# A change to a kernel

A Trainium2 kernel in raw Bass. Each change is traced through the code before it is run; then its result is given, and at the end why.

## The inputs

From the reference program:

~~~python
D_MODEL = 1024
BATCH = 1
SEQ = 512
DEPTH = 2
DEC_BATCH = 8
DEC_SEQ = 16
PAST_LEN = 256
CHUNK = 64
N_HEADS = 8
HEAD_DIM = 64
ATT_W = N_HEADS * HEAD_DIM
IDX_HEADS = 4
IDX_DIM = 64
TOPK_MAX = 256
CONV_W = 512
CONV_K = 3
D_FF = 2816
Q_BLOCK = 64
ROPE_THETA = 10000.0
EPS = 1e-6
NEG = -1e30
IDX_SCALE = (IDX_DIM ** -0.5) * (IDX_HEADS ** -0.5)
IN_SIZES = (ATT_W, ATT_W, ATT_W, IDX_HEADS * IDX_DIM, IDX_DIM, IDX_HEADS, CONV_W, CONV_W, CONV_W, 2 * D_MODEL)
W_IN_COLS = sum(IN_SIZES)
kernel_name = 'dsa_shortconv_macaron_stream_step'
_drawn_inputs = setup_inputs
def setup_inputs(seed: int = 0) -> dict:
    key = jax.random.key(seed)
    ks = jax.random.split(key, 20)
    f = jnp.float32
    def w(k, shape, fan_in):
        return jax.random.normal(k, shape, f) * (fan_in ** -0.5)
    def gain(k, shape):
        return 1.0 + 0.01 * jax.random.normal(k, shape, f)
    return {
        'x_prompt': jax.random.normal(ks[0], (BATCH, SEQ, D_MODEL), f),
        'x_sample': jax.random.normal(ks[1], (DEC_BATCH, DEC_SEQ, D_MODEL), f),
        'cache_k': jax.random.normal(ks[2], (DEPTH, DEC_BATCH, PAST_LEN, N_HEADS, HEAD_DIM), f),
        'cache_v': jax.random.normal(ks[3], (DEPTH, DEC_BATCH, PAST_LEN, N_HEADS, HEAD_DIM), f),
        'cache_kidx': jax.random.normal(ks[4], (DEPTH, DEC_BATCH, PAST_LEN, IDX_DIM), f),
        'state_conv': jax.random.normal(ks[5], (DEPTH, DEC_BATCH, CONV_K - 1, CONV_W), f),
        'ffn1_norm': gain(ks[6], (DEPTH, D_MODEL)),
        'ffn1_up': w(ks[7], (DEPTH, D_MODEL, 2 * D_FF), D_MODEL),
        'ffn1_down': w(ks[8], (DEPTH, D_FF, D_MODEL), D_FF),
        'mix_norm': gain(ks[9], (DEPTH, D_MODEL)),
        'w_in': w(ks[10], (DEPTH, D_MODEL, W_IN_COLS), D_MODEL),
        'conv_w': w(ks[11], (DEPTH, CONV_K, CONV_W), CONV_K),
        'w_branch': w(ks[12], (DEPTH, ATT_W + CONV_W, D_MODEL), ATT_W),
        'w_out': w(ks[13], (DEPTH, D_MODEL, D_MODEL), D_MODEL),
        'ffn2_norm': gain(ks[14], (DEPTH, D_MODEL)),
        'ffn2_up': w(ks[15], (DEPTH, D_MODEL, 2 * D_FF), D_MODEL),
        'ffn2_down': w(ks[16], (DEPTH, D_FF, D_MODEL), D_FF),
        'final_norm': gain(ks[17], (D_MODEL,)),
    }
def setup_inputs(seed=0):
    import zlib
    import numpy as np
    out = dict(_drawn_inputs(seed))
    spreads = {}
    factors = {'ffn1_norm': 4.025,
     'ffn2_norm': 51.784,
     'final_norm': 188.797,
     'mix_norm': 3.648,
     'cache_k': 3.185,
     'cache_v': 4.357}
    for name, (base, spread) in spreads.items():
        noise = np.random.default_rng([zlib.crc32(name.encode()), seed]).standard_normal(out[name].shape)
        drawn = base * np.exp(spread * noise) if base else spread * noise
        out[name] = __import__('jax').numpy.asarray(drawn.astype(out[name].dtype))
    for name, factor in factors.items():
        out[name] = (out[name] * factor).astype(out[name].dtype)
    return out
~~~

## The kernel

This version passes the check below. Parts that the changes do not touch are left out, as marked.

~~~python
from contextlib import ExitStack
import numpy as np
import concourse.bass as bass
from concourse import mybir
D_MODEL, SEQ, DEPTH, STREAMS, NEW, PAST = 1024, 512, 2, 8, 16, 256
HEADS, HD, ATT_W = 8, 64, 512
IDX_HEADS, CONV_W, D_FF = 4, 512, 2816
EPS = 1e-6
TOP_PROMPT = min(256, SEQ // 4)
TOP_STREAM = min(256, (PAST + NEW) // 4)
P = 128
T = SEQ + STREAMS * NEW
KEYS = PAST + NEW
HALF = T // 2
KB = D_MODEL // P
# ... lines 16 to 18 left out
AB = ATT_W // P
CB = CONV_W // P
# ... lines 21 to 28 left out
NJ = len(JOBS)
# ... lines 30 to 61 left out
PROJ = V_AT + KB // 2 + 3 * CB
PROJ_RES = 3 + 2 * AB + 1 + 3 * CB
GATE_PLAIN = 2
GATE_JOBS = KB - GATE_PLAIN
# ... lines 66 to 70 left out
GATE_AT = MIX_AT + PROJ
# ... lines 72 to 83 left out
IDX_COLS = {1: 2 * P, 2: 3 * P, 3: 4 * P, 4: PAST + P}
# ... lines 85 to 87 left out
ATT_UNITS, ITEMS = [], []
# ... lines 89 to 94 left out
NU, NI, PAIRS = len(ATT_UNITS), len(ITEMS), HEADS // 2
# ... lines 96 to 121 left out
R = mybir.dt.float32r
# ... lines 123 to 126 left out
def build(nc, wts, x_in, gains_in, cos_in, sin_in, ident_in, bmask_in, convw_in, state_in,
          kcache_in, vcache_in, kidx_in, y_out, k_out, v_out, ki_out, conv_out):
    ctx = ExitStack()
    with ctx:
# ... lines 131 to 143 left out
        g_hi, g_hi_at = new("g_hi", [P, KB, T], R)
# ... lines 145 to 158 left out
        qT = at("qT", [P, AB, T], F, mix_at)
# ... lines 160 to 188 left out
        tmp, _ = new("tmp", [P, 3, T])
# ... lines 190 to 288 left out
            def count(self, L, k):
                return L * self.per_layer + (k + self.ahead)
# ... lines 291 to 296 left out
        tile_done = Signal("tile_done", TILES)
        evacuated = Signal("evacuated", RESULTS, 2)
# ... lines 299 to 371 left out
        conv_gated = Signal("conv_gated", CB)
        tails_kept = Signal("tails_kept", CB)
        o_conv_hi = Signal("o_conv_hi", CB)
        o_conv_lo = Signal("o_conv_lo", CB)
# ... lines 376 to 394 left out
        o_kept = Signal("o_kept", NI)
        o_att_hi = Signal("o_att_hi", AB)
# ... lines 397 to 443 left out
        def _(sp):
# ... lines 445 to 457 left out
            def pair_free(L, q):
                sp.wait_ge(strip_ready["S3"].sem, strip_ready["S3"].count(L, q + 1))
                sp.wait_ge(sums_done["S4"].sem, sums_done["S4"].count(L, q + 1))
                sp.wait_ge(strip_ready["A22"].sem, strip_ready["A22"].count(L, q + 1))
# ... lines 462 to 498 left out
            for L in range(DEPTH):
                load_ffn(L, 0, FFN1_AT, 0)
                for n in range(PROJ + 3 * GATE_PLAIN):
# ... lines 502 to 505 left out
                    if n == PROJ + 2:
                        sp.wait_ge(o_kept.sem, o_kept.count(L, NI))
                        load_gate_job(L, 0)
                        sp.wait_ge(o_conv_hi.sem, o_conv_hi.count(L, CB))
# ... lines 510 to 532 left out
        def _(pool):
# ... lines 534 to 574 left out
            def gate_conv(L, ct):
                pool.wait_ge(conv_step.sem, conv_step.count(L, 5 * ct + 5))
                pool.wait_ge(evacuated.sem, evacuated.count(L, CONV_RES + 3 * ct + 3))
                nc.gpsimd.tensor_tensor(tmp[:, 2, :], tmp[:, 0, :], tmp[:, 2, :], ALU.mult).then_inc(conv_gated.sem, 1)
# ... lines 579 to 656 left out
        def _(pe):
# ... lines 658 to 927 left out
            def branch(L, i, part_):
                if part_ == 0:
                    pe.wait_ge(br_ready.sem, br_ready.count(L, i + 1))
                if i:
                    pe.wait_ge(weighed.sem, weighed.count(L, 2 * i - 1 + part_))
                else:
                    pe.wait_ge(mixed.sem, mixed.count(L, 3 * GATE_PLAIN - 2 + part_))
                for c in range(AB):
                    b = part_ * AB + c
                    w = [z[:, b // 2, b % 2 * P:(b % 2 + 1) * P] for z in (br_hi, br_lo)]
                    a = [z[:, b, :] for z in (g_hi, g_lo)]
                    for n, (u, v) in enumerate(((0, 0), (0, 1), (1, 0))):
                        for half in range(2):
                            ins = nc.tensor.matmul(y_banks(i)[part_][:, half, :], w[u], a[v][:, half * HALF:(half + 1) * HALF],
                                                   start=c == n == 0, stop=c == AB - 1 and n == 2)
# ... lines 943 to 962 left out
            def logits(L, u):
                kind, a, h = ATT_UNITS[u]
                if kind == "stream":
# ... lines 966 to 972 left out
                    for c in range(AB):
# ... lines 974 to 990 left out
            def turn(L, u):
                kind, b, _ = ATT_UNITS[u]
                if u >= 2 and ATT_UNITS[u - 2][0] == "prompt":
# ... lines 994 to 996 left out
                if kind == "stream":
# ... lines 998 to 1000 left out
                for c in range(blocks_of(u)):
                    src = strips[:, b % 2, :] if kind == "stream" and c == 2 else probs[u % 3][:, c * P:(c + 1) * P]
                    ins = nc.tensor.transpose(turn_banks[u % 2][:, c * P:(c + 1) * P], src, ident[:, :])
                ins.then_inc(turned.sem, 1)
            def weigh(L, item):
                u = ITEMS[item][-1]
                kind, a, h = ATT_UNITS[u]
                nb = blocks_of(u)
                out = out_banks[item % 2]
                if item >= 2:
                    pe.wait_ge(o_kept.sem, o_kept.count(L, item - 1))
                if kind == "stream":
                    pe.wait_ge(pT_hi.sem, pT_hi.count(L, u + 1))
                    for b in range(nb):
                        for c in range(AB):
# ... lines 1016 to 1033 left out
            def turn_rows(L, u):
                b = ATT_UNITS[u][1]
# ... lines 1036 to 1042 left out
            for L in range(DEPTH):
# ... lines 1044 to 1061 left out
                for part_ in range(2):
                    pe.wait_ge(lo_ready.sem, lo_ready.count(L, n + 1))
                    for c in range(KB // 2):
                        b = KB // 2 * part_ + c
# ... lines 1066 to 1087 left out
                for _ in range(1 + AB):
# ... lines 1089 to 1098 left out
                for step in range(NU + 3):
                    if step == 3:
                        pe.wait_ge(evacuated.sem, evacuated.count(L, m))
                    if step < NU and step in (ITEMS[ITEM_OF[step]][0],):
                        logits(L, step)
                    if 0 <= step - 5 < NU and ATT_UNITS[step - 5][0] == "stream":
# ... lines 1105 to 1116 left out
                    if 0 <= step - 2 < NU:
                        turn(L, step - 2)
                    if 0 <= step - 3 < NU and step - 3 == ITEMS[ITEM_OF[step - 3]][-1]:
# ... lines 1120 to 1122 left out
                for j in range(GATE_PLAIN):
                    for g in range(2):
                        if j == 0 and g:
                            pe.wait_ge(o_kept.sem, o_kept.count(L, NI))
                        pe.wait_ge(evacuated.sem, evacuated.count(L, GATE_RES + (2 * j + g - 1 if j else 0)))
                        pe.wait_ge(lo_ready.sem, lo_ready.count(L, GATE_AT + 3 * j + g + 1))
                        for c in range(KB):
                            ins = passes(res(g), (3 * j + g) % 2, c, h_hi[:, c, :], h_lo[:, c, :], c == 0, c == KB - 1)
                        ins.then_inc(tile_done.sem, 1)
                    pe.wait_ge(o_att_lo.sem, o_att_lo.count(L, AB))
                    pe.wait_ge(lo_ready.sem, lo_ready.count(L, GATE_AT + 3 * j + 3))
                    pe.wait_ge(mixed.sem, mixed.count(L, 3 * j))
                    for part_ in range(2):
                        for c in range(AB):
                            b = part_ * AB + c
                            ins = passes(bank[:, 2 * part_:2 * part_ + 2, 0:HALF], (3 * j + 2) % 2, b,
                                         g_hi[:, b, :], g_lo[:, b, :], c == 0, c == AB - 1)
                    ins.then_inc(tile_done.sem, 1)
                for i in range(GATE_JOBS):
                    if i == 0:
                        pe.wait_ge(evacuated.sem, evacuated.count(L, OUT_RES))
# ... lines 1144 to 1155 left out
                    gate_product(L, i, "M5", job_banks(i)[2], "S1", [z["T1"] for z in (T_hi, T_lo)], True)
# ... lines 1157 to 1159 left out
                    gate_product(L, i, "M6", job_banks(i)[1], "S2", [z["T2"] for z in (T_hi, T_lo)], False)
# ... lines 1161 to 1166 left out
                    gate_product(L, i, "M7", job_banks(i)[1], "S3", [z["T3"] for z in (T_hi, T_lo)], False)
# ... lines 1168 to 1171 left out
                    gate_product(L, i, "M4", job_banks(i)[1], "A22", [z["T4"] for z in (T_hi, T_lo)], False)
# ... lines 1173 to 1175 left out
                    gate_product(L, i, "M3", job_banks(i)[2], "S4", [z[:, 4:8, HALF:T] for z in (h_hi, h_lo)], False)
# ... lines 1177 to 1189 left out
        def _(act):
# ... lines 1191 to 1210 left out
            def closing(L, n0, m0, p, next_q=None, cols=KB * P):
                for j in range(KB):
                    more = (L, p) != (DEPTH - 1, 3) or j + 2 < KB
                    if j < KB - 1 and more and not (j == 0 and p == 2):
# ... lines 1215 to 1221 left out
                    if next_q and j == KB - 5:
                        hi_strip(*next_q, "S1")
                        hi_strip(*next_q, "A22")
                    if next_q and j == KB - 4:
                        hi_strip(*next_q, "S4", early=True)
                if more:
                    split(L, n0 + KB + 1)
                root(L, p)
            def hi_strip(L, q, name, product=None, early=False):
                k = job(q)[1]
                cols = slice(0, width(k))
                block_ = {"A11": 0, "A12": 1, "A22": 3, "S3": 2}
# ... lines 1234 to 1240 left out
                src = raw_pair[k % 2][:, block_[name], cols] if name in block_ else (S1_sum[:, cols] if name == "S1" else S2_sum(k)[:, cols])
# ... lines 1242 to 1284 left out
            def keep_first_half(L, f, p, early, late):
                _, _, c = half_block(p)
                nc.scalar.activation(b11_hi[c], early, ACT.Copy)
                nc.scalar.activation(g_sums[c][:, G_AT["T3"], :], late, ACT.Copy).then_inc(g_hi_done.sem, 1)
# ... lines 1289 to 1314 left out
            def hi_sums(L, f, name):
                act.wait_ge(T_summed.sem, T_summed.count(L, 8 * f + ("T1", "T2", "T3", "T4").index(name) + 1))
                nc.scalar.activation(T_hi[name][:, :, :], T_sum[name][:, :, :], ACT.Copy).then_inc(T_hi_done.sem, 1)
            def first_job(L, f, q, n, m):
                act.wait_ge(tile_done.sem, tile_done.count(L, n - 1))
                hi_strip(L, q, "S2")
                hi_strip(L, q, "A11")
                hi_sums(L, f, "T3")
# ... lines 1323 to 1325 left out
                hi_sums(L, f, "T4")
# ... lines 1327 to 1329 left out
                hi_strip(L, q, "S3")
# ... lines 1331 to 1334 left out
                hi_strip(L, q + 1, "S2", "M6")
# ... lines 1336 to 1339 left out
                hi_strip(L, q + 1, "S3", "M7")
                hi_strip(L, q + 1, "S1", "M5")
# ... lines 1342 to 1345 left out
                hi_strip(L, q + 1, "A22", "M4")
                keep_u_one(L, q + 1)
                hi_strip(L, q + 1, "S4", "M3")
                silus(L, q)
                hi_strip(L, q + 2, "S2", "M6")
                hi_strip(L, q + 2, "A12", "M2")
                keep_u_two(L, q + 1)
                hi_strip(L, q + 2, "S3", "M7")
                hi_strip(L, q + 2, "S1", "M5")
                m1_to_middle(L, q + 2, m)
                keep_g(L, q)
            def jobs(L, f, q, n, m):
                first_job(L, f, q, n, m)
                for k in range(2, NJ):
                    more = k + 1 < NJ
                    if k > 2 and k != FIRST_DOWN:
                        m1_to_middle(L, q + k, m)
                    if more:
                        hi_strip(L, q + k + 1, "A11", "M1")
                    hi_strip(L, q + k, "A22", "M4")
# ... lines 1366 to 1368 left out
                    if more:
                        hi_strip(L, q + k + 1, "S2", "M6")
                    hi_strip(L, q + k, "S4", "M3")
                    if is_up(k - 1):
                        silus(L, q + k - 1)
                    if more:
# ... lines 1375 to 1385 left out
                    if second_half(k - 1) and more and not is_up(k + 1):
                        keep_g_sums(L, q + k - 1)
                    if more:
                        hi_strip(L, q + k + 1, "S3", "M7")
                        hi_strip(L, q + k + 1, "S1", "M5")
# ... lines 1391 to 1394 left out
            def ffn(L, f, n0, m0):
# ... lines 1396 to 1403 left out
                hi_sums(L, f, "T1")
                hi_sums(L, f, "T2")
                if L == f == 0:
                    hi_strip(L, q, "S1")
                    hi_strip(L, q, "A22")
                    hi_strip(L, q, "S4", early=True)
                n0, m0 = n0 + 2 * PLAIN, m0 + 2 * PLAIN
                jobs(L, f, q, n0, m0)
                if f == 0:
                    act.wait_ge(strip_ready["S1"].sem, strip_ready["S1"].count(L, NJ))
                    act.wait_ge(strip_ready["S4"].sem, strip_ready["S4"].count(L, NJ))
# ... lines 1415 to 1417 left out
            def gate_strip(L, i, name):
                q = NJ + i
                product_ = {"A11": "M1", "S1": "M5", "S2": "M6", "A12": "M2", "S3": "M7", "A22": "M4", "S4": "M3"}[name]
                block_ = {"A11": 0, "A12": 1, "A22": 3, "S3": 2}
                if i:
                    act.wait_ge(product_done[product_].sem, product_done[product_].count(L, q))
                elif name in ("A11", "S2"):
                    act.wait_ge(tile_done.sem, tile_done.count(L, OUT_AT - 1))
                elif name in ("A12", "S3"):
                    act.wait_ge(tile_done.sem, tile_done.count(L, OUT_AT))
                if name[0] == "A":
                    sem, count = gate_pairs_landed(L, i)
                    act.wait_ge(sem, count)
                else:
                    act.wait_ge(sums_done[name].sem, sums_done[name].count(L, q + 1))
                src = raw_pair[i % 2][:, block_[name], :] if name in block_ else (S1_sum[:, :] if name == "S1" else gate_S2(i))
                nc.scalar.activation(strip_hi[name][:, :], src, ACT.Copy).then_inc(strip_hi_done[name].sem, 1)
            def gate_T(L, name):
                act.wait_ge(T_summed.sem, T_summed.count(L, 4 + ("T1", "T3", "T2", "T4").index(name) + 1))
                nc.scalar.activation(T_hi[name][:, :, :], T_sum[name][:, :, :], ACT.Copy).then_inc(T_hi_done.sem, 1)
# ... lines 1438 to 1482 left out
            def place_q(L, b):
                if b >= 2:
                    act.wait_ge(logits_done.sem, logits_done.count(L, 5 * (b - 2) + 1))
                for par in range(2):
                    dst = q_diag[64 * par:64 * par + 64, b % 2, :].rearrange(
                        "p (c two t) -> p c two t", c=AB, two=2)[:, :, par, :]
                    src = qT[64 * par:64 * par + 64, :, SEQ + NEW * b:SEQ + NEW * (b + 1)]
# ... lines 1490 to 1500 left out
            def take_turned(L, u):
                kind, a, h = ATT_UNITS[u]
                nb, item = blocks_of(u), ITEM_OF[u]
                src = turn_banks[u % 2][:, 0:nb * P]
                if kind == "stream":
# ... lines 1506 to 1515 left out
            def split_kq(L, pair):
# ... lines 1517 to 1519 left out
                nc.scalar.activation(q_hi[pair % 2][:, :], qT[:, pair, 0:SEQ], ACT.Copy).then_inc(kq_hi.sem, 1)
# ... lines 1521 to 1525 left out
            def take_rows(L, u):
                b = ATT_UNITS[u][1]
# ... lines 1528 to 1555 left out
            for L in range(DEPTH):
# ... lines 1557 to 1563 left out
                def swap_halves():
# ... lines 1565 to 1570 left out
                    scale = HD ** -0.5 if 3 <= turns < 3 + AB else 1.0
# ... lines 1572 to 1581 left out
                def conv_hi(ct):
                    act.wait_ge(conv_gated.sem, conv_gated.count(L, ct + 1))
                    nc.scalar.activation(g_hi[:, AB + ct, :], tmp[:, 2, :], ACT.Copy).then_inc(o_conv_hi.sem, 1)
                def conv_result(n, m, part_=None):
                    ct, what = divmod(n - CONV_AT, 3)
                    taps = ((tmp[:, 2, :], 2), (tap1[:, :], 1), (tmp[:, 1, :], 0))
                    if what == 1 and part_ != 1:
# ... lines 1589 to 1594 left out
                        if ct:
                            act.wait_ge(o_conv_lo.sem, o_conv_lo.count(L, ct))
# ... lines 1597 to 1601 left out
                    if what == 1 and part_ != 0:
# ... lines 1603 to 1605 left out
                    if what == 0 and ct and part_ != 1:
# ... lines 1607 to 1630 left out
                for what in (["rope"] * 3 + ["half", "rope"] + ["rope"] * (2 * AB - 1) + ["v"] * (KB // 2)
# ... lines 1632 to 1661 left out
                for step in range(NU + 4):
                    if 0 <= step - 4 < NU and ATT_UNITS[step - 4][0] == "stream":
                        take_rows(L, step - 4)
                    if 0 <= step - 2 < NU:
                        take_turned(L, step - 2)
                    if step < NU:
                        kind, b, _ = ATT_UNITS[step]
# ... lines 1669 to 1671 left out
                        if kind == "stream" and b + 1 < STREAMS:
# ... lines 1673 to 1679 left out
                        load_cache(L, step // 5 + 2)
                    if step - 1 in LATE_DONE:
                        split(L, CONV_AT + EARLY_CONV + LATE_DONE[step - 1] + 2)
                    if step - 2 in LATE_DONE:
                        conv_result(CONV_AT + EARLY_CONV + LATE_DONE[step - 2], CONV_RES + EARLY_CONV + LATE_DONE[step - 2], 0)
# ... lines 1685 to 1696 stand in the diff
                def open_gate(j, g):
# ... lines 1698 to 1712 stand in the diff
                gate_strip(L, 0, "S2")
                gate_B(L, 1)
                gate_B(L, 2)
                gate_strip(L, 0, "S4")
                gate_strip(L, 0, "A12")
                gate_strip(L, 0, "S3")
                branch_hi(L, 0)
                for i in range(GATE_JOBS):
                    q, more = NJ + i, i + 1 < GATE_JOBS
                    act.wait_ge(product_done["M1"].sem, product_done["M1"].count(L, q + 1))
                    if i:
                        act.wait_ge(gated.sem, gated.count(L, 2 * GATE_PLAIN + 4 * i - 1))
                    nc.scalar.activation(job_banks(i)[1], job_banks(i)[0], ACT.Copy).then_inc(m1_in_middle.sem, 1)
                    if i:
# ... lines 1727 to 1733 stand in the diff
                    act.wait_ge(product_done["M6"].sem, product_done["M6"].count(L, q + 1))
# ... lines 1735 to 1742 stand in the diff
                    else:
                        act.wait_ge(mixed.sem, mixed.count(L, 3 * GATE_PLAIN))
                    nc.scalar.activation(gate(0, early), job_banks(i)[0], ACT.Sigmoid).then_inc(gated.sem, 1)
                    if more:
                        gate_strip(L, i + 1, "A12")
# ... lines 1748 to 1753 stand in the diff
                        for j in range(4, KB - 1):
                            keep_m(L, j, "M6")
                    act.wait_ge(late_sums.sem, late_sums.count(L, 2 * i + 1))
                    nc.scalar.activation(gate(1, late), gate(1, late), ACT.Sigmoid).then_inc(gated.sem, 1)
                    act.wait_ge(product_done["M4"].sem, product_done["M4"].count(L, q + 1))
                    nc.scalar.activation(gate(1, early), job_banks(i)[1], ACT.Sigmoid).then_inc(gated.sem, 1)
                    if more:
                        gate_strip(L, i + 1, "A22")
# ... lines 1762 to 1765 left out
                    if more:
# ... lines 1767 to 1778 left out
        def _(dve):
            def leave(L, n, m, s, out, scaled_by, factor=None):
                dve.wait_ge(tile_done.sem, tile_done.count(L, n + 1))
                if factor is None:
                    ins = nc.vector.tensor_tensor(halves(out), res(s), halves(scaled_by), ALU.mult)
                else:
                    ins = nc.vector.scalar_tensor_tensor(out=halves(out), in0=res(s), scalar=factor,
                                                         in1=halves(scaled_by), op0=ALU.mult, op1=ALU.mult)
                ins.then_inc(evacuated.sem, 1)
# ... lines 1788 to 1823 left out
            def lo_weights(L, n):
                s = n % 2
                dve.wait_ge(lo_ready.sem, lo_ready.count(L, n))
                dve.wait_ge(hi_ready.sem, hi_ready.count(L, n + 1))
                nc.vector.tensor_tensor(w_lo[:, s, :], w_raw[:, s, :], w_hi[:, s, :].bitcast(F),
                                        ALU.subtract).then_inc(lo_ready.sem, 1)
            def closing(L, n0, m0, p, factor, next_q=None):
# ... lines 1831 to 1847 left out
                for j in range(KB):
# ... lines 1849 to 1851 left out
                    if last and opens_stage(L, p):
                        lo_weights(L, n0 + KB)
# ... lines 1854 to 1856 left out
                    if next_q and j == KB - 6:
                        add_strips(*next_q, "S1")
                        add_strips(*next_q, "S2")
                    if next_q and j == KB - 5:
                        add_strips(*next_q, "S3")
                        first_fourth(*next_q)
                    if next_q and j == KB - 4:
                        lo_strip(*next_q, "S1")
                        lo_strip(*next_q, "A22")
# ... lines 1866 to 1868 left out
            def add_strips(L, q, name):
# ... lines 1870 to 1873 left out
                if name == "S1":
                    sem, count = pairs_landed(L, q)
                    if q:
                        dve.wait_ge(strip_ready["S1"].sem, strip_ready["S1"].count(L, q))
                    dve.wait_ge(sem, count)
                    out, a, b, op = S1_, raw_[:, 2, cols], raw_[:, 3, cols], ALU.add
                elif name == "S2":
                    dve.wait_ge(sums_done["S1"].sem, sums_done["S1"].count(L, q + 1))
                    if q >= 2:
                        dve.wait_ge(strip_ready["S4"].sem, strip_ready["S4"].count(L, q if k == 0 else q - 1))
                    out, a, b, op = S2_, S1_, raw_[:, 0, cols], ALU.subtract
                elif name == "S3":
                    out, a, b, op = raw_[:, 2, cols], raw_[:, 0, cols], raw_[:, 2, cols], ALU.subtract
                else:
                    dve.wait_ge(strip_ready["S2"].sem, strip_ready["S2"].count(L, q + 1))
                    out, a, b, op = S2_, raw_[:, 1, cols], S2_, ALU.subtract
                nc.vector.tensor_tensor(out, a, b, op).then_inc(sums_done[name].sem, 1)
            def lo_strip(L, q, name):
# ... lines 1892 to 1894 left out
                src = {"S1": S1_sum[:, cols], "S2": S2_sum(k)[:, cols], "S4": S2_sum(k)[:, cols], "S3": raw_[:, 2, cols],
                       "A11": raw_[:, 0, cols], "A12": raw_[:, 1, cols], "A22": raw_[:, 3, cols]}[name]
# ... lines 1897 to 1958 left out
            def lo_first_half(L, f, p, early, late):
                c = half_block(p)[2]
                nc.vector.tensor_tensor(g_sums[c][:, G_AT["T1"], :], late, early, ALU.subtract)
                dve.wait_ge(g_hi_done.sem, g_hi_done.count(L, f * FB + p + 1))
                nc.vector.tensor_tensor(b11_lo[c], early, b11_hi[c].bitcast(F), ALU.subtract).then_inc(g_ready.sem, 1)
            def add_second_half(L, q):
# ... lines 1965 to 1969 left out
                t1, t2, t3, t4 = [sums[:, G_AT[t], :] for t in ("T1", "T2", "T3", "T4")]
# ... lines 1971 to 2013 left out
            def first_fourth(L, q):
                dve.wait_ge(sums_done["S2"].sem, sums_done["S2"].count(L, q + 1))
                nc.vector.tensor_tensor(S4_sum[:, :], raw_pair[0][:, 1, :], S2_sum(0),
                                        ALU.subtract).then_inc(sums_done["S4"].sem, 1)
            def first_fourth_lo(L, q):
                dve.wait_ge(strip_hi_done["S4"].sem, strip_hi_done["S4"].count(L, q + 1))
                nc.vector.tensor_tensor(strip_lo["S4"][:, :], S4_sum[:, :], strip_hi["S4"][:, :].bitcast(F),
                                        ALU.subtract).then_inc(strip_ready["S4"].sem, 1)
# ... lines 2022 to 2039 left out
                add_strips(L, q + 1, "S1")
                add_strips(L, q + 1, "S2")
                add_strips(L, q + 1, "S3")
# ... lines 2043 to 2047 left out
                add_strips(L, q + 1, "S4")
# ... lines 2049 to 2057 left out
                add_strips(L, q + 2, "S1")
                add_strips(L, q + 2, "S2")
                add_strips(L, q + 2, "S3")
                lo_strip(L, q + 2, "S2")
                lo_strip(L, q + 1, "S4")
                add_strips(L, q + 2, "S4")
# ... lines 2064 to 2069 left out
            def jobs(L, f, q, n):
                first_job(L, f, q, n)
                for k in range(2, NJ):
                    more = k + 1 < NJ
# ... lines 2074 to 2086 left out
                        add_strips(L, q + k + 1, "S1")
                        add_strips(L, q + k + 1, "S2")
                        add_strips(L, q + k + 1, "S3")
# ... lines 2090 to 2093 left out
                        add_strips(L, q + k + 1, "S4")
# ... lines 2095 to 2165 left out
                    add_strips(L, q, "S2")
# ... lines 2167 to 2194 left out
                            add_strips(L, q, "S3")
# ... lines 2196 to 2203 left out
            def gate_add_tokens(L, name):
                one, two = x[:, 0:4, :], x[:, 4:KB, :]
                early, late = slice(0, HALF), slice(HALF, T)
                if name == "T1":
                    dve.wait_ge(h_scaled_done.sem, h_scaled_done.count(L, 2 * KB))
                    dve.wait_ge(o_att_lo.sem, o_att_lo.count(L, AB))
# ... lines 2210 to 2217 left out
            def gate_lo_T(L, name):
                dve.wait_ge(T_hi_done.sem, T_hi_done.count(L, 4 + ("T1", "T2", "T3", "T4").index(name) + 1))
                nc.vector.tensor_tensor(T_lo[name][:, :, :], T_sum[name][:, :, :], T_hi[name][:, :, :].bitcast(F),
                                        ALU.subtract).then_inc(T_ready.sem, 1)
# ... lines 2222 to 2226 left out
            def gate_add(L, i, name):
                q, raw_ = NJ + i, raw_pair[i % 2]
                if name == "S1":
                    sem, count = gate_pairs_landed(L, i)
                    dve.wait_ge(sem, count)
                    dve.wait_ge(strip_ready["S1"].sem, strip_ready["S1"].count(L, q))
                    out, a, b, op = S1_sum[:, :], raw_[:, 2, :], raw_[:, 3, :], ALU.add
                elif name == "S2":
                    dve.wait_ge(sums_done["S1"].sem, sums_done["S1"].count(L, q + 1))
                    dve.wait_ge(strip_ready["S4"].sem, strip_ready["S4"].count(L, q))
                    out, a, b, op = gate_S2(i), S1_sum[:, :], raw_[:, 0, :], ALU.subtract
                elif name == "S3":
                    out, a, b, op = raw_[:, 2, :], raw_[:, 0, :], raw_[:, 2, :], ALU.subtract
                else:
                    dve.wait_ge(strip_ready["S2"].sem, strip_ready["S2"].count(L, q + 1))
                    out, a, b, op = gate_S2(i), raw_[:, 1, :], gate_S2(i), ALU.subtract
                nc.vector.tensor_tensor(out, a, b, op).then_inc(sums_done[name].sem, 1)
            def gate_lo(L, i, name):
                q, raw_ = NJ + i, raw_pair[i % 2]
                src = {"S1": S1_sum[:, :], "S2": gate_S2(i), "S4": gate_S2(i), "S3": raw_[:, 2, :],
                       "A11": raw_[:, 0, :], "A12": raw_[:, 1, :], "A22": raw_[:, 3, :]}[name]
                dve.wait_ge(strip_hi_done[name].sem, strip_hi_done[name].count(L, q + 1))
                nc.vector.tensor_tensor(strip_lo[name][:, :], src, strip_hi[name][:, :].bitcast(F),
                                        ALU.subtract).then_inc(strip_ready[name].sem, 1)
# ... lines 2251 to 2264 left out
            def add_head(L, u):
                t, h = IDX_UNITS[u]
                dve.wait_ge(relu_done.sem, relu_done.count(L, u + 1))
                part_ = prob[:, u % 2, 0:IDX_COLS[t]]
# ... lines 2269 to 2271 left out
                else:
                    dve.wait_ge(idx_added.sem, idx_added.count(L, u))
                    ins = nc.vector.scalar_tensor_tensor(out=scores_of(t), in0=part_, scalar=weight,
# ... lines 2275 to 2332 left out
            def row_max(L, u):
                kind, a, _ = ATT_UNITS[u]
                n = unit_columns(u)
                mask = zero[:, 0:1].to_broadcast([P, n]) if kind == "stream" else masks[:, a * n // 2:a * n // 2 + n]
# ... lines 2337 to 2343 left out
            def invert(L, u):
                kind, b, _ = ATT_UNITS[u]
                to = 3 if kind == "stream" else u % 3
                if kind == "stream" and b:
# ... lines 2348 to 2350 left out
                if kind == "stream":
# ... lines 2352 to 2357 left out
            def keep_out(L, u):
                kind, a, h = ATT_UNITS[u]
                out = out_banks[ITEM_OF[u] % 2]
                lanes = [slice(64 * par, 64 * par + 64) for par in range(2)]
                if kind == "stream":
                    dve.wait_ge(o_rows_turned.sem, o_rows_turned.count(L, a + 1))
                    o = out[:, P:2 * P].rearrange("p (c n) -> p c n", c=AB)
                    for par, lane in enumerate(lanes):
                        ins = nc.vector.tensor_copy(qT[lane, :, SEQ + NEW * a:SEQ + NEW * (a + 1)],
                                                    o[lane, :, NEW * par:NEW * (par + 1)])
                else:
                    dve.wait_ge(pv_done.sem, pv_done.count(L, ITEM_OF[u] + 1))
                    for par, lane in enumerate(lanes):
                        ins = nc.vector.tensor_copy(qT[lane, h // 2, a * P:(a + 1) * P],
                                                    out[lane, par * P:(par + 1) * P])
                ins.then_inc(o_kept.sem, 1)
            def pT_lo(L, u):
                _, a, h = ATT_UNITS[u]
# ... lines 2376 to 2384 left out
            def lo_q(L, pair):
                dve.wait_ge(kq_hi.sem, kq_hi.count(L, pair + 1))
                nc.vector.tensor_tensor(q_lo[:, pair, 0:SEQ], qT[:, pair, 0:SEQ], q_hi[pair % 2][:, :].bitcast(F),
# ... lines 2388 to 2415 left out
            add_strips(0, 0, "S1")
            for L in range(DEPTH):
# ... lines 2418 to 2464 left out
                rope_next(qT[:, 0, :], HD ** -0.5)
# ... lines 2466 to 2468 left out
                rope_next(qT[:, 1, :], HD ** -0.5)
                for u in range(10, 16):
                    add_head(L, u)
                rope_next(qT[:, 2, :], HD ** -0.5)
# ... lines 2473 to 2479 left out
                for out, factor in [(qT[:, 3, :], HD ** -0.5)] + [(kT[:, c, :], None) for c in range(AB)]:
# ... lines 2481 to 2489 left out
                dve.wait_ge(roped.sem, roped.count(L, 3 + 2 * AB))
# ... lines 2491 to 2502 left out
                def conv_result(n, m, s):
                    ct, what = divmod(n - CONV_AT, 3)
                    if what == 0:
                        if ct:
                            dve.wait_ge(conv_gated.sem, conv_gated.count(L, ct))
                        else:
                            dve.wait_ge(r2_done.sem, r2_done.count(L, 1))
                        leave(L, n, m, s, tmp[:, 0, :], r2[:, :])
# ... lines 2511 to 2515 left out
                    else:
                        dve.wait_ge(evacuated.sem, evacuated.count(L, m))
                        leave(L, n, m, s, tmp[:, 0, :], r[:, :])
                def conv_lo(ct):
                    dve.wait_ge(o_conv_hi.sem, o_conv_hi.count(L, ct + 1))
                    nc.vector.tensor_tensor(g_lo[:, AB + ct, :], tmp[:, 2, :], g_hi[:, AB + ct, :].bitcast(F),
                                            ALU.subtract).then_inc(o_conv_lo.sem, 1)
                for tile in range(EARLY_CONV):
# ... lines 2524 to 2529 left out
                    if tile % 3 == 0 and tile:
                        conv_lo(tile // 3 - 1)
# ... lines 2532 to 2539 left out
                def scale_row(c):
                    nc.vector.scalar_tensor_tensor(out=x[:, c, :], in0=x[:, c, :], scalar=gain[:, c:c + 1], in1=r[:, :],
                                                   op0=ALU.mult, op1=ALU.mult).then_inc(h_scaled_done.sem, 1)
                for step in range(NU + 4):
                    done = [tile + EARLY_CONV for tile, c in (PIECES[step] if step < NU + 3 else []) if c == KB - 1]
                    if 0 <= step - 1 < NU:
# ... lines 2546 to 2551 stand in the diff
                        lo_k(L, step // 10 + 1)
                    for tile in done:
                        conv_result(CONV_AT + tile, CONV_RES + tile, 0)
                    if 0 <= step - 2 < NU and ATT_UNITS[step - 2][0] == "prompt":
# ... lines 2556 to 2558 left out
                    if step % 10 == 7 and step // 10 + 1 < PAIRS:
                        lo_v(L, step // 10 + 1)
                    if 0 <= step - 5 < NU and ATT_UNITS[step - 5][0] == "stream":
                        keep_out(L, step - 5)
                    if 0 <= step - 4 < NU and ATT_UNITS[step - 4][0] == "prompt" and step - 4 == ITEMS[ITEM_OF[step - 4]][-1]:
# ... lines 2564 to 2576 stand in the diff
                    dve.wait_ge(tile_done.sem, tile_done.count(L, n))
                    nc.vector.tensor_tensor(halves(tmp[:, part_, :]), bank[:, 2 * part_:2 * part_ + 2, 0:HALF],
                                            halves(tmp[:, part_, :]), ALU.mult).then_inc(mixed.sem, 1)
                def make_plain(j):
                    weigh_y(j, 0)
# ... lines 2582 to 2608 stand in the diff
                gate_lo(L, 0, "S2")
                gate_add(L, 0, "S4")
                gate_lo_B(L, 1)
                make_plain(1)
# ... lines 2613 to 2618 stand in the diff
                for i in range(GATE_JOBS):
                    q, more = NJ + i, i + 1 < GATE_JOBS
                    if i:
                        gate_lo(L, i, "S4")
# ... lines 2623 to 2638 stand in the diff
                            lo_m(L, j, "M7")
                    if more:
                        gate_lo(L, i + 1, "A22")
                    else:
                        for j in range(4, KB - 2):
# ... lines 2644 to 2650 left out
                    if not more:
# ... lines 2652 to 2659 left out
                    if more:
# ... lines 2661 to 2665 left out
            for j, a, b in Y_PARTS:
                part_ = quarters(x[:, j, :])[:, a:b, :]
                nc.vector.scalar_tensor_tensor(out=part_, in0=part_, scalar=gain[:, j:j + 1], in1=spread_out[:, a:b, :],
                                               op0=ALU.mult, op1=ALU.mult).then_inc(y_scaled, 1)
def unit_columns(u):
    kind, a, _ = ATT_UNITS[u]
    return KEYS if kind == "stream" else (a + 1) * P
def blocks_of(u):
    return (unit_columns(u) + P - 1) // P
def kernel(x_prompt, x_sample, cache_k, cache_v, cache_kidx, state_conv, ffn1_norm, ffn1_up, ffn1_down,
# ... lines 2676 to 2702 left out
    for L in range(DEPTH):
# ... lines 2704 to 2712 left out
        for j in range(1, AB):
            put(cols(q, j))
        for j in range(AB):
# ... lines 2716 to 2718 left out
        for j in range(CB):
# ... lines 2720 to 2732 left out
    for L in range(DEPTH):
# ... lines 2734 to 2741 left out
    stream = np.arange(P) // NEW
    kc = a["cache_k"].reshape(DEPTH, STREAMS, PAST, AB, P).transpose(0, 1, 4, 3, 2)
    vc = a["cache_v"].reshape(DEPTH, STREAMS, 2, P, ATT_W).transpose(0, 1, 3, 2, 4)
    kidx = a["cache_kidx"].reshape(DEPTH, 4, 2, PAST, HD).transpose(0, 2, 4, 1, 3)
    arrays = {
# ... lines 2747 to 2752 left out
        "bmask_in": np.where(stream[:, None] == stream[None, :], 0.0, NEG).astype(f32),
        "convw_in": a["conv_w"].reshape(DEPTH, 3, CB, P).transpose(0, 3, 2, 1),
        "state_in": a["state_conv"].reshape(DEPTH, STREAMS, 2, CB, P).transpose(0, 4, 3, 1, 2),
        "kcache_in": kc.reshape(DEPTH, STREAMS, P, AB, PAST),
# ... lines 2757 to 2759 left out
    outs = {"y_out": (P, KB * T), "k_out": (DEPTH, P, AB, T), "v_out": (DEPTH, P, TT, ATT_W),
            "ki_out": (DEPTH, HD, T), "conv_out": (DEPTH, P, CB, 2 + 2 * STREAMS)}
# ... lines 2762 to 2781 left out
~~~

## The check

Each version is built for the chip and then run in the instruction-level simulator with its race detector on. The run must end, and the outputs must be finite and agree with the reference within bounds. A version can fail by a data race, a semaphore race, a deadlock, NaN or inf, wrong values, a read of memory that it has not written, or a refusal by the build. The simulator fills memory that was never written with NaN and refuses most reads of bytes that still belong to an earlier tile. The race detector takes semaphore waits and drains, with what follows from them, as order. Queue order serves between TensorE's matmuls and transposes, except in the row-tile case below; on another engine it does not order a compute instruction's write after an earlier compute instruction's read, whatever the distance. It also counts as data races, when nothing orders them, two engines on one PSUM bank and 32-partition quadrant, reads included; two matmuls from different row tiles of one tiling mode into one bank and quadrant; and two Pool instructions in which different Q7 cores both read or both write the same 16 partitions, the cores being counted from each operand's start partition. A wait on an engine's compute instruction covers its earlier compute instructions. Most reads of SBUF or PSUM bytes last written under another tensor's name are refused, padding included.

## Change 1, to the kernel above

~~~diff
--- before.py
+++ after.py
@@ -1685,12 +1685,12 @@
                     if step - 3 in LATE_DONE:
                         conv_result(CONV_AT + EARLY_CONV + LATE_DONE[step - 3], CONV_RES + EARLY_CONV + LATE_DONE[step - 3], 1)
                 split(L, GATE_AT + 2)
+                act.wait_ge(o_kept.sem, o_kept.count(L, NI))
+                for c in range(AB):
+                    nc.scalar.activation(g_hi[:, c, :], qT[:, c, :], ACT.Copy).then_inc(o_att_hi.sem, 1)
                 conv_hi(CB - 1)
                 act.wait_ge(tails_kept.sem, tails_kept.count(L, CB))
                 act.dma_start(conv_out[L], tails[:, :, :]).then_inc(tails_stored.sem, 16)
-                act.wait_ge(o_kept.sem, o_kept.count(L, NI))
-                for c in range(AB):
-                    nc.scalar.activation(g_hi[:, c, :], qT[:, c, :], ACT.Copy).then_inc(o_att_hi.sem, 1)
                 def gate(row, cols):
                     return tmp[:, row, cols]
                 early, late = slice(0, HALF), slice(HALF, T)
@@ -1698,15 +1698,17 @@
                     act.wait_ge(evacuated.sem, evacuated.count(L, GATE_RES + 2 * j + g + 1))
                     nc.scalar.activation(tmp[:, g, :], tmp[:, g, :], ACT.Sigmoid).then_inc(gated.sem, 1)
                 open_gate(0, 0)
-                for name in ("T1", "T2", "T3", "T4"):
-                    gate_T(L, name)
                 split(L, GATE_AT + 3)
                 open_gate(0, 1)
+                gate_T(L, "T1")
+                gate_T(L, "T2")
                 split(L, GATE_AT + 4)
-                gate_strip(L, 0, "S1")
+                gate_T(L, "T3")
+                gate_T(L, "T4")
                 gate_strip(L, 0, "A22")
                 split(L, GATE_AT + 5)
                 open_gate(1, 0)
+                gate_strip(L, 0, "S1")
                 open_gate(1, 1)
                 gate_strip(L, 0, "A11")
                 gate_B(L, 0)
@@ -1727,7 +1729,6 @@
                         gate_strip(L, i, "S4")
                     if more:
                         gate_strip(L, i + 1, "A11")
-                        gate_strip(L, i + 1, "S1")
                     else:
                         for j in range(4):
                             keep_m(L, j, "M5")
@@ -1735,8 +1736,6 @@
                     if i:
                         act.wait_ge(late_sums.sem, late_sums.count(L, 2 * i))
                     nc.scalar.activation(gate(2, early), job_banks(i)[1], ACT.Copy).then_inc(u_one_kept.sem, 1)
-                    if more:
-                        gate_strip(L, i + 1, "S2")
                     act.wait_ge(product_done["M2"].sem, product_done["M2"].count(L, q + 1))
                     if i:
                         act.wait_ge(mixed.sem, mixed.count(L, 3 * GATE_PLAIN + i))
@@ -1748,6 +1747,8 @@
                     act.wait_ge(product_done["M7"].sem, product_done["M7"].count(L, q + 1))
                     nc.scalar.activation(gate(2, late), job_banks(i)[1], ACT.Copy).then_inc(u_two_kept.sem, 1)
                     if more:
+                        gate_strip(L, i + 1, "S1")
+                        gate_strip(L, i + 1, "S2")
                         gate_strip(L, i + 1, "S3")
                     else:
                         split(L, OUT_AT)
@@ -2546,6 +2547,8 @@
                         invert(L, step - 1)
                     if step < NU:
                         row_max(L, step)
+                    if step < NU and ATT_UNITS[step][0] == "stream":
+                        scale_row(ATT_UNITS[step][1])
                     if step == 0:
                         lo_v(L, 0)
                     if step % 10 == 3 and step // 10 + 1 < PAIRS:
@@ -2564,13 +2567,12 @@
                         keep_out(L, step - 4)
                     if step - 3 in LATE_DONE and LATE_DONE[step - 3] % 3 == 0:
                         conv_lo((EARLY_CONV + LATE_DONE[step - 3]) // 3 - 1)
-                    if step % 5 == 1 and step // 5 < KB:
-                        scale_row(step // 5)
-                conv_lo(CB - 1)
+                leave(L, GATE_AT, 0, 0, tmp[:, 0, :], r[:, :])
                 for c in range(AB):
                     dve.wait_ge(o_att_hi.sem, o_att_hi.count(L, c + 1))
                     nc.vector.tensor_tensor(g_lo[:, c, :], qT[:, c, :], g_hi[:, c, :].bitcast(F),
                                             ALU.subtract).then_inc(o_att_lo.sem, 1)
+                conv_lo(CB - 1)
                 def weigh_y(j, part_):
                     n = GATE_AT + 3 * j + 3
                     dve.wait_ge(gated.sem, gated.count(L, 2 * j + 2))
@@ -2582,27 +2584,24 @@
                     weigh_y(j, 1)
                     dve.wait_ge(mixed.sem, mixed.count(L, 3 * j + 2))
                     nc.vector.tensor_tensor(m_row(j), halves(tmp[:, 0, :]), halves(tmp[:, 1, :]), ALU.add).then_inc(mixed.sem, 1)
+                leave(L, GATE_AT + 1, 0, 1, tmp[:, 1, :], r[:, :])
                 gate_add_tokens(L, "T1")
-                leave(L, GATE_AT, 0, 0, tmp[:, 0, :], r[:, :])
+                lo_weights(L, GATE_AT + 3)
                 gate_add_tokens(L, "T3")
                 gate_add_tokens(L, "T2")
+                gate_lo_T(L, "T1")
+                make_plain(0)
                 gate_add_tokens(L, "T4")
-                gate_lo_T(L, "T1")
-                leave(L, GATE_AT + 1, 0, 1, tmp[:, 1, :], r[:, :])
+                lo_weights(L, GATE_AT + 4)
                 gate_lo_T(L, "T2")
-                lo_weights(L, GATE_AT + 3)
-                gate_lo_T(L, "T3")
-                gate_lo_T(L, "T4")
-                gate_add(L, 0, "S1")
-                gate_add(L, 0, "S2")
-                gate_add(L, 0, "S3")
-                make_plain(0)
-                lo_weights(L, GATE_AT + 4)
-                gate_lo(L, 0, "S1")
-                gate_lo(L, 0, "A22")
                 dve.wait_ge(mixed.sem, mixed.count(L, 3))
                 leave(L, GATE_AT + 3, 0, 0, tmp[:, 0, :], r[:, :])
+                gate_add(L, 0, "S1")
                 lo_weights(L, GATE_AT + 5)
+                gate_add(L, 0, "S2")
+                gate_lo(L, 0, "S1")
+                gate_add(L, 0, "S3")
+                gate_lo_T(L, "T3")
                 leave(L, GATE_AT + 4, 0, 1, tmp[:, 1, :], r[:, :])
                 gate_lo(L, 0, "A11")
                 gate_lo_B(L, 0)
@@ -2613,6 +2612,8 @@
                 gate_lo(L, 0, "A12")
                 gate_lo(L, 0, "S3")
                 branch_lo(L, 0)
+                gate_lo_T(L, "T4")
+                gate_lo(L, 0, "A22")
                 gate_lo(L, 0, "S4")
                 gate_lo_B(L, 2)
                 early, late = slice(0, HALF), slice(HALF, T)
@@ -2623,16 +2624,16 @@
                     if more:
                         gate_lo(L, i + 1, "A11")
                         gate_add(L, i + 1, "S1")
-                        gate_lo(L, i + 1, "S1")
                         gate_add(L, i + 1, "S2")
                         gate_add(L, i + 1, "S3")
-                        gate_lo(L, i + 1, "S2")
-                        gate_add(L, i + 1, "S4")
                         gate_lo(L, i + 1, "A12")
                     dve.wait_ge(u_two_kept.sem, u_two_kept.count(L, q + 1))
                     dve.wait_ge(product_done["M5"].sem, product_done["M5"].count(L, q + 1))
                     nc.vector.tensor_tensor(tmp[:, 1, late], job_banks(i)[2], tmp[:, 2, late], ALU.add).then_inc(late_sums.sem, 1)
                     if more:
+                        gate_lo(L, i + 1, "S1")
+                        gate_lo(L, i + 1, "S2")
+                        gate_add(L, i + 1, "S4")
                         gate_lo(L, i + 1, "S3")
                     else:
                         for j in range(4):
~~~

### Trace

**Step 1. The diff in order.**
- ACT, 1685: the `o_kept` wait and the four `g_hi[:, c, :]` copies (`o_att_hi`) now precede `conv_hi(CB - 1)` and the `tails` DMA.
- ACT, 1698: `gate_T` calls are spread around `split(GATE_AT+3)`, `open_gate(0, 1)` and `split(GATE_AT+4)`; strip "S1" comes after "A22" and `open_gate(1, 0)`.
- ACT, 1727 to 1748: strips S1 and S2 of job i+1 move to after the M7 copy.
- DVE, 2546 and 2564: `scale_row(c)` moves to the stream steps.
- DVE, 2567: `leave(L, GATE_AT, ...)` into `tmp[:, 0, :]` now follows the loop. `conv_lo(CB - 1)` moves behind the four `g_lo[:, c, :]` writes (`o_att_lo`).
- DVE, 2582 on: `leave(GATE_AT+1)`, `lo_weights`, T sums, T lows, `make_plain(0)` and S1, S2, S3, A22 are reordered; T4 and A22 lows move after `branch_lo(L, 0)`.
- DVE, 2623 on: S1 and S2 lows and the S4 sum of job i+1 move after the `late_sums` add.

**Step 2. T counters.** Does the new interleaving break a count? DVE still sums in the order T1, T3, T2, T4, as `("T1", "T3", "T2", "T4").index(name)` expects. ACT still runs T1, T2, T3, T4, matching `T_hi_done` 4+1 to 4+4. The four `gate_lo_T` calls also keep that order. Counts agree.

**Step 3. A cycle around make_plain(0)?** DVE waits for `gated` count 2 there. ACT reaches it through `open_gate(0, 0)` (`evacuated` GATE_RES+1), `split(GATE_AT+3)` and `open_gate(0, 1)` (GATE_RES+2). DVE has issued both `leave` calls by then. ACT's T1 and T2 need T_summed 5 and 7, which DVE produces before `make_plain(0)`. T4 on ACT needs the sum that DVE issues after `make_plain(0)`, and nothing in `make_plain(0)` needs T4. The waits inside `split` are left out; no cycle shows in printed lines.

**Step 4. Job loop strips.** For i=0 and more true, ACT takes S1, S2, S3 after `u_two_kept`. DVE waits `u_two_kept` and then runs S1, S2 lows, the S4 sum and S3 low. The S4 sum needs `strip_ready["S2"]` q+2, just issued. The S1 and S2 sums precede them. This order is live.

**Step 5. scale_row.** `place_q` waits on `5 * (b - 2) + 1`, so streams sit at units 0, 5, ..., 35. Row c is scaled at step 5c rather than 5c+1, for c = 0 to 7. Eight rows are still scaled, so `h_scaled_done` reaches its count. Any other reader of `x` here is left out.

**Step 6. Who reads the last conv row?** `conv_hi(CB - 1)`, with CB = 4, writes `g_hi[:, 7, :]`; `conv_lo(CB - 1)` writes `g_lo[:, 7, :]`. The first plain gate job's third tile on PE runs `for part_ in range(2): for c in range(AB)` with `b = part_ * AB + c`. Thus b runs 0 to 7, and `passes` reads `g_hi[:, b, :], g_lo[:, b, :]`. Its last trip reads row 7 of both.

**Step 7. Which waits order that read?** For j = 0 they are `o_att_lo` count AB = 4, `lo_ready` GATE_AT+3 and `mixed` count 0, which asks for no gate-phase mix. The earlier g = 0 and g = 1 tiles add `o_kept` NI, `evacuated` GATE_RES and two `lo_ready` counts. None names `o_conv_lo` or `o_conv_hi`.

Before the change, DVE issued `conv_lo(CB - 1)` ahead of all four `o_att_lo` increments, so the wait covered it, and through its `o_conv_hi` wait it covered the ACT write too. Now the fourth `o_att_lo` increment precedes `conv_lo(CB - 1)`. A wait covers earlier instructions, not later ones.

**Step 8. Could lo_ready close it?** Count GATE_AT+3 needs the low weights of tile GATE_AT+2. DVE prints no such call after the loop; the producer is left out. Its high half comes from `split(L, GATE_AT + 2)`, which ACT issues before `conv_hi(CB - 1)`, so that half does not cover the conv write. Nothing printed ties it to the later DVE `conv_lo`. Nothing closes this: PE can read row 7 while DVE and ACT still have to write it.

**Step 9. tmp row 0.** Pool's `gate_conv` for ct = 3 reads `tmp[:, 0, :]`. The moved `leave(L, GATE_AT, ...)` overwrites it. Formerly `conv_lo(CB - 1)` carried `o_conv_hi` and hence `conv_gated` 4 first. Printed waits now give only `tile_done` GATE_AT+1. For earlier tiles `conv_result` explicitly waits `conv_gated`. Left-out Pool lines might order this one, so it is a second, less certain race.

**Step 10. Weighing.** Liveness looks sound. The unordered g_hi/g_lo row 7 accesses hold on every schedule for the detector, and tmp row 0 is a likely companion that may be met sooner. Both belong to the same class. Stale values could follow, but the forecast is a reported data race.

Verdict before the run: it fails with a data race (chance of passing: 4 in 100).

### Result

The version failed with a data race.

~~~text
RaceCondition: Single-core race (core 0)
WRITE(tmp_97) without proper synchronization with prior op READ(tmp_97) which is Pool instruction #201, but this WRITE is only synchronized with Pool instructions through #193.
Prior Instruction I-1576 :  PL TensorTensor wait:S[evacuated]>=40 out=[dt.float32@tmp_97_set+1280:[[1920, 128], [1, 640]]] in=[dt.float32@tmp_97_set:[[1920, 128], [1, 640]], dt.float32@tmp_97_set+1280:[[1920, 128], [1, 640]]] op=AluOpType.mult  update:S[conv_gated]++1
Current Instruction I-31154 : DVE TensorTensor wait:S[tile_done]>=43 out=[dt.float32@tmp_97_set:[[1920, 128], [1, 640]]] in=[dt.float32@lin0_set:[[1024, 128], [512, 2], [1, 320]], dt.float32@r_85_set:[[640, 128], [1, 640]]] op=AluOpType.mult  update:S[evacuated]++1
~~~

## Trying a fix

Step 9 found it: Pool #201 (I-1576) is `gate_conv` reading `tmp[:, 0, :]`; I-31154 is the moved `leave(L, GATE_AT, ...)`, synchronized only through Pool #193. A `conv_gated` wait at the write keeps the move. Step 7's row 7 gap needs PE to wait for `o_conv_lo`.

~~~diff
--- before.py
+++ after.py
@@ -1131,4 +1131,5 @@
                         ins.then_inc(tile_done.sem, 1)
                     pe.wait_ge(o_att_lo.sem, o_att_lo.count(L, AB))
+                    pe.wait_ge(o_conv_lo.sem, o_conv_lo.count(L, CB))
                     pe.wait_ge(lo_ready.sem, lo_ready.count(L, GATE_AT + 3 * j + 3))
                     pe.wait_ge(mixed.sem, mixed.count(L, 3 * j))
@@ -2568,4 +2569,5 @@
                     if step - 3 in LATE_DONE and LATE_DONE[step - 3] % 3 == 0:
                         conv_lo((EARLY_CONV + LATE_DONE[step - 3]) // 3 - 1)
+                dve.wait_ge(conv_gated.sem, conv_gated.count(L, CB))
                 leave(L, GATE_AT, 0, 0, tmp[:, 0, :], r[:, :])
                 for c in range(AB):
~~~

The fourth `conv_gated` increment follows Pool's read of row 0, so `leave` may overwrite it. The fourth `o_conv_lo` increment covers DVE's row 7 write and, through `o_conv_hi`, ACT's. Neither wait closes a cycle in printed lines: Pool needs only conv work, and `conv_lo(CB - 1)` precedes every DVE wait for the PE's third tile. The remaining risk is a hidden race from the moved `make_plain(0)`, T sums or `scale_row`, whose storage and waits are partly left out. Chance of passing: 79 in 100.

The patched version passed the check.

The run confirms that no reported fault remains; the patched version was not run on a chip. The `conv_gated` wait cures the race in `tmp[:, 0, :]`. The `o_conv_lo` wait was not tested alone, and its need rests in part on the left-out `lo_ready` producer. It orders more than needed: it also holds `part_` 0, which reads rows 0 to 3, and so gives up its overlap with `conv_lo(CB - 1)`. Inside the loop, before `part_` 1, it would do.

## Why change 1 failed

A write must be ordered, by waits or drains and what follows from them, after an earlier read on another engine; the check states this rule. DVE's earlier `conv_gated` wait, in `conv_result` for ct = 3, asks for count 3 and leaves the last Pool product uncovered. Before the change, `conv_lo(CB - 1)` stood ahead of the `leave`, and its `o_conv_hi` wait followed ACT's wait for `conv_gated` 4.

The Trainium skill's page "Trainium Architecture — The Big Picture" calls unsynchronised access by parallel engines a real hazard, so a chip could multiply overwritten values. No chip run shows whether it happens.

The trace in hindsight. Step 9 decided it: it named the Pool read, the moved `leave` and the lost chain through `o_conv_hi`. It called this pair the less certain one; step 10 allowed that it may be met sooner, and the run reported it.

Recounted: `conv_gated` 4 is needed and DVE holds 3; row AB + 3 is 7; `T_summed` 5 and 7 are right.

The message settles step 9's doubt that left-out Pool lines might order the write. The row 7 race of steps 6 to 8 was never reported: the failing run ended at the first race, and the patched version holds both waits, so its pass does not prove that race. "Nothing closes this" in step 8 and "on every schedule" in step 10 therefore claim more than the printed lines and the runs show. Steps 3, 5 and 8 leaned in part on left-out `split` bodies, readers of `x` and a left-out `lo_ready` producer.

To carry over. When a step such as `conv_lo(CB - 1)` is moved behind others on its queue, list the instructions that now precede it. Check that each of their accesses is still ordered, without the waits inside the step, against earlier conflicting accesses on other engines. Check also whether another engine took one of their increments as a sign that the step's own work was done.
